# A change to a kernel

A Trainium2 kernel in Tile. Each change is traced through the code before it is run; then its result is given, and at the end why.

## The inputs

From the reference program:

~~~python
D_MODEL = 1024
BATCH = 1
SEQ = 1024
DEPTH = 2
CHUNK = 64
N_META = 16
EPS = 1e-6
GLA_HEADS = 4
GLA_DV = D_MODEL // 2 // GLA_HEADS
GLA_DK = GLA_DV // 2
GLA_LOWRANK = 16
GLA_TAU = 16.0
FOX_DH = 64
FOX_HEADS = D_MODEL // 2 // FOX_DH
Q_BLOCK = 128
FORGET_BIAS_INIT = 4.0
D_FF = 128 * (-(-8 * D_MODEL // (3 * 128)))
CONV_W = 3
GLA_WIDTH = GLA_HEADS * GLA_DV
FOX_WIDTH = FOX_HEADS * FOX_DH
MIX_WIDTH = GLA_WIDTH + FOX_WIDTH
IN_SIZES = (GLA_HEADS * GLA_DK, GLA_HEADS * GLA_DK, GLA_WIDTH, GLA_WIDTH, GLA_LOWRANK,
            FOX_WIDTH, FOX_WIDTH, FOX_WIDTH, FOX_HEADS)
N_IN = sum(IN_SIZES)
kernel_name = "hymba_style_gla_fox_convffn_streaming"
_drawn_inputs = setup_inputs
def setup_inputs(seed: int = 0) -> dict:
    key = jax.random.key(seed)
    ks = jax.random.split(key, 16)
    def nrm(k, shape, scale):
        return jax.random.normal(k, shape, jnp.float32) * scale
    return {
        'x': nrm(ks[0], (BATCH, SEQ, D_MODEL), 1.0),
        'meta_tokens': nrm(ks[1], (N_META, D_MODEL), 1.0),
        'attn_norm': 1.0 + nrm(ks[2], (DEPTH, D_MODEL), 0.02),
        'w_in': nrm(ks[3], (DEPTH, D_MODEL, N_IN), D_MODEL ** -0.5),
        'w_alpha_up': nrm(ks[4], (DEPTH, GLA_LOWRANK, GLA_HEADS * GLA_DK), GLA_LOWRANK ** -0.5),
        'b_alpha': nrm(ks[5], (DEPTH, GLA_HEADS * GLA_DK), 0.1),
        'b_forget': FORGET_BIAS_INIT + nrm(ks[6], (DEPTH, FOX_HEADS), 0.5),
        'gla_norm': 1.0 + nrm(ks[7], (DEPTH, GLA_WIDTH), 0.02),
        'fox_norm': 1.0 + nrm(ks[8], (DEPTH, FOX_WIDTH), 0.02),
        'w_out': nrm(ks[9], (DEPTH, MIX_WIDTH, D_MODEL), MIX_WIDTH ** -0.5),
        'ffn_norm': 1.0 + nrm(ks[10], (DEPTH, D_MODEL), 0.02),
        'w_up': nrm(ks[11], (DEPTH, D_MODEL, 2 * D_FF), D_MODEL ** -0.5),
        'conv_w': nrm(ks[12], (DEPTH, CONV_W, 2 * D_FF), CONV_W ** -0.5),
        'conv_b': nrm(ks[13], (DEPTH, 2 * D_FF), 0.02),
        'w_down': nrm(ks[14], (DEPTH, D_FF, D_MODEL), D_FF ** -0.5),
        'final_norm': 1.0 + nrm(ks[15], (D_MODEL,), 0.02),
    }
def setup_inputs(seed=0):
    import zlib
    import numpy as np
    out = dict(_drawn_inputs(seed))
    spreads = {}
    factors = {'gla_norm': 5.837,
     'fox_norm': 3.224,
     'ffn_norm': 3.241,
     'conv_b': 3.03,
     'final_norm': 2.872}
    for name, (base, spread) in spreads.items():
        noise = np.random.default_rng([zlib.crc32(name.encode()), seed]).standard_normal(out[name].shape)
        drawn = base * np.exp(spread * noise) if base else spread * noise
        out[name] = __import__('jax').numpy.asarray(drawn.astype(out[name].dtype))
    for name, factor in factors.items():
        out[name] = (out[name] * factor).astype(out[name].dtype)
    return out
~~~

## The kernel

This version passes the check below. Parts that the changes do not touch are left out, as marked.

~~~python
from contextlib import ExitStack
import numpy as np
import concourse.bass as bass
import concourse.tile as tile
from concourse import mybir
from concourse._compat import with_exitstack
from concourse.masks import make_identity
F32 = mybir.dt.float32
F32R = mybir.dt.float32r
BF16 = mybir.dt.bfloat16
AF = mybir.ActivationFunctionType
ALU = mybir.AluOpType
AX = mybir.AxisListType
PSUM = bass.MemoryType.PSUM
DRAM = bass.MemoryType.DRAM
D = 1024
SEQ = 1024
DEPTH = 2
META = 16
T = META + SEQ
KD = D // 128
NFF = 22
EPS = 1e-6
BIG = 3.0e38
CH = [(0, 400), (400, 384), (784, 256)]
CH_LAST = [(8, 392), (400, 384), (784, 256)]
CH_OUT = [(16, 512), (528, 256), (784, 256)]
CTILES = [(0, 4), (4, 7), (7, 9)]
FT, NT, FIRST = 116, 9, 112
CH_FOX = [(0, 344), (344, 348), (692, 348)]
SCORES = [(0, 460), (460, 464), (924, 116)]
LOW = 924
P_BUFS = 3
NSLOT = 33
M_GK, M_GQ, M_GV, M_GR, M_REM, M_FQ, M_FK, M_FV, M_WO, M_UP = 0, 2, 4, 8, 12, 13, 17, 21, 25, 33
N_M = M_UP + 2 * NFF
V_AN, V_FN, V_BA, V_CW, V_CB, V_GN, V_XN, V_BF = 0, 8, 16, 18, 150, 194, 198, 202
NV = 203
# ... lines 39 to 44 stand in the diff
FEED = 2
N_DMA_SUM = 5
class Slots:
    def __init__(self):
        self.free = []
        self.lent = []
    def add(self, pool, n, prefix):
        ids = [(pool, f"{prefix}{i}") for i in range(n)]
        self.free += ids
        return ids
    def drop(self, ids):
        for i in ids:
            self.free.remove(i)
    def get(self, dtype, name, shape=(128, T), first=()):
        id = next((i for i in self.free if i in first), None) or next(i for i in self.free if i not in self.lent)
        self.free.remove(id)
        pool, tag = id
        t = pool.tile(list(shape), dtype, tag=tag, name=name)
        return Slot(t, id)
    def put(self, *slots):
        for s in slots:
            self.free.append(s.id)
class Slot:
    def __init__(self, t, id):
        self.t, self.id = t, id
    def __getitem__(self, i):
        return self.t[i]
class Rings:
    def __init__(self, pool):
        self.pool, self.next, self.stream = pool, {}, False
        self.tags = [{"raw": range(4), "lo": range(4, 7), "hi": range(7, 10)},
                     {"raw": range(2), "hi": range(2, 6), "lo": range(6, 10)}]
    def leave_stream(self):
        age = {}
        for t, ids in self.tags[True].items():
            i = self.next.get((t, True), 0)
            age[t] = [ids[(i + k) % len(ids)] for k in range(len(ids))]
            self.next.pop((t, False), None)
        (r0, r1), (h0, h1, h2, h3), (l0, l1, l2, l3) = age["raw"], age["hi"], age["lo"]
        self.tags[False] = {"raw": [r0, r1, l0, l1], "hi": [h0, h2, h3], "lo": [h1, l2, l3]}
        self.stream = False
    def tile(self, shape, dtype, tag, name, bufs=None):
        key = tag, self.stream
        i = self.next.get(key, 0)
        self.next[key] = i + 1
        ids = self.tags[self.stream][tag]
        return self.pool.tile(shape, dtype, tag=f"w{ids[i % len(ids)]}", name=name)
class PsumTags:
    def __init__(self, tags):
        self.tags = tags
    def tile(self, shape, dtype, tag, name):
        pool, tag, bufs = self.tags[tag]
        return pool.tile(shape, dtype, tag=tag, name=name, bufs=bufs)
class Work:
    def __init__(self):
        self.q, self.left, self.boxes, self.debt = [], 0.0, [], 0.0
    def after(self, box):
        i = self.boxes.index(box) + 1
        return self.boxes[i] if i < len(self.boxes) else None
    def add(self, gen, cost):
        self.q.append(gen)
        self.left += cost
    def run(self, us):
        us += self.debt
        while us > 0 and self.q:
            try:
                c = next(self.q[0])
                us -= c
                self.left -= c
            except StopIteration:
                self.q.pop(0)
        self.debt = us if self.q else 0.0
    def drain(self):
        self.run(1e9)
        self.debt = 0.0
def mm_us(n):
    return max(n / 2400.0, 0.107) + 0.0025
class Kern:
    def __init__(self, ctx, tc, hT0, wm, wd, vec, wau, out):
        self.tc, self.nc, self.ctx = tc, tc.nc, ctx
# ... lines 125 to 141 left out
        self.slots = Slots()
        self.slots.add(ctx.enter_context(tc.tile_pool(name="slots", bufs=1)), NSLOT, "s")
        dp = ctx.enter_context(tc.tile_pool(name="dr", bufs=1, space=DRAM))
# ... lines 145 to 149 left out
        self.cd = dp.tile([8, T], F32, name="cd")
# ... lines 151 to 155 left out
    def weights(self, src, slots=None, keep=None, vec=False):
# ... lines 157 to 159 left out
        if slots:
            HI, LO = slots
        for k0 in range(0, nk, 4):
# ... lines 163 to 165 left out
            if slots:
# ... lines 167 to 190 left out
    def stream(self, tiles):
        ahead = None
        for i, (src, f) in enumerate(tiles):
            w = ahead if ahead is not None else self.weights(src)
            ahead = self.weights(tiles[i + 1][0]) if i + 1 < len(tiles) else None
# ... lines 196 to 206 left out
    def unit(self, pp, box, src, ks, xs, c0, n, evac, feed=()):
# ... lines 208 to 228 left out
    def add_tile(self, work, pp, src, xs, chunks, evac, ks=range(KD), w=None, feed=None, vec=False):
# ... lines 230 to 235 left out
    def dense3(self, pp, w, xs, chunks, evac):
        pss = [pp.tile([128, 512], F32, tag="mm", name="mm") for _ in chunks]
# ... lines 238 to 244 left out
    def inv_rms(self, out, total, y0, a, count, pin=False, view=lambda x: x):
        nc = self.nc
        log = lambda: nc.scalar.activation(view(y0), total, AF.Ln, scale=1.0 / count, bias=self.eps[:total.shape[0], :])
# ... lines 248 to 263 left out
    def norm_begin(self, tp, gain):
        s = self.slots
# ... lines 266 to 288 left out
    def norm_scale(self, nm, pp, c0, n, tag="mm"):
# ... lines 290 to 318 left out
    def log_sigmoid(self, dst, tmp, x, b, one):
        nc = self.nc
        nc.scalar.activation(tmp, x, AF.Abs, bias=b)
        nc.scalar.activation(tmp, tmp, AF.Exp, scale=-1.0)
        nc.scalar.activation(tmp, tmp, AF.Ln, bias=one)
        nc.vector.tensor_scalar(out=dst, in0=x, scalar1=b, scalar2=0.0, op0=ALU.add, op1=ALU.min)
        nc.vector.tensor_tensor(out=dst, in0=dst, in1=tmp, op=ALU.subtract)
    def head(self, tiles, pp, nm, feed):
        s = self.slots
# ... lines 328 to 333 left out
        for j, (c0, n) in enumerate(CH):
            for t, (src, evac) in enumerate(tiles):
                if j == 0:
                    pair = [s.get(F32R, "wl", (128, KD, 128)) for _ in range(2)] if t else None
# ... lines 338 to 373 left out
    def gla_products(self, lyr, p, gp, pp, nm, g):
        nc = self.nc
        s = self.slots
# ... lines 377 to 379 left out
        g["gv"] = [s.get(F32, "gv", (128, 8, 128)) for _ in range(2)]
# ... lines 381 to 396 left out
    def gv_store(self, gv, gvm, hh):
        nc = self.nc
        def st(t0, nt, src, meta):
# ... lines 400 to 403 left out
        return st
    def to_natural(self, pp, src, c0, n, store):
        nc = self.nc
        t0, t1 = CTILES[[c for c, _ in CH].index(c0)]
# ... lines 408 to 417 left out
    def gla_decay(self, lyr, p, gp, pp, g):
# ... lines 419 to 432 left out
        nc.vector.tensor_tensor(out=Br, in0=Ar[:, :, 63:64].to_broadcast([128, 16, 64]), in1=Ar,
                                op=ALU.subtract)
        nc.vector.tensor_tensor(out=B[:, 0:META], in0=A[:, META - 1:META].to_broadcast([128, META]),
# ... lines 436 to 440 left out
    def gla_steps(self, lyr, p, gp, pp, g, fill):
# ... lines 442 to 445 left out
        for (c0, n), (t0, t1) in zip([(0, META), (META, 384)] + CH[1:], [(0, 1), (1, 4)] + CTILES[1:]):
# ... lines 447 to 486 left out
            for hh in range(2):
# ... lines 488 to 496 left out
                nc.vector.tensor_tensor(out=on[:rows, :nt, :], in0=ps,
                                        in1=y0.unsqueeze(2).to_broadcast([rows, nt, 128]), op=ALU.mult)
# ... lines 499 to 509 left out
        self.slots.put(gk, gq, *gv)
    def fox_products(self, lyr, p, work, sp, pp, nm, q):
        nc = self.nc
        s = self.slots
# ... lines 514 to 519 left out
        q["Vm"] = Vm = self.vmp.tile([FT, 2, 2, 64], F32R, tag="Vm", name="Vm", bufs=2)
# ... lines 521 to 540 left out
        def natural(vt, c0, n):
            t0 = 3 * [c for c, _ in CH_FOX].index(c0)
            tr = pp.tile([128, 4, 128], F32, tag="tr", name="tr")
            for j in range(3):
                o = self.start_of(t0 + j) - c0
                nc.tensor.transpose(tr[:FT, j, :], vt[:, o:o + FT], self.ident[:])
            nt = min(3, NT - 1 - t0)
            for e in range(2):
                d = slice(64 * e, 64 * e + 64)
                self.split(V[e][:FT, t0:t0 + nt, 0, :], V[e][:FT, t0:t0 + nt, 1, :], tr[:FT, :nt, d])
                if nt < 3:
                    self.split(Vm[:, e, 0, :], Vm[:, e, 1, :], tr[:FT, 2, d])
# ... lines 553 to 558 left out
    def fox_free(self, q):
        self.slots.put(*q["qA"], *q["kA"], *q["kL"], *q["V"])
    def gr_products(self, lyr, h, work, ap, pp, nm, dst=None):
        nc = self.nc
        def ev(ps, c0, n):
# ... lines 564 to 572 left out
            nc.scalar.activation(y, e, AF.Ln, bias=self.ones[:, 0:1])
# ... lines 574 to 583 left out
    def rows_of(i):
        return FT if i else FIRST
    @staticmethod
    def start_of(i):
        return FIRST + FT * (i - 1) if i else 0
    def fox_scores(self, e, i, q, cb, den, ap, pp):
        nc = self.nc
        rows = self.rows_of(i)
        kend = self.start_of(i) + rows
        qs = slice(kend - rows, kend)
        m = ap.tile([128, 3], F32, tag="m", name="m", bufs=4)
        Ps = []
        for c0, n in SCORES:
            if c0 >= kend:
                break
            k1 = min(c0 + n, kend)
            n = k1 - c0
            S = pp.tile([128, 512], F32, tag="S", name="S")
            nc.tensor.matmul(S[:rows, :n], q["qA"][e][:, qs], q["kA"][e][:, c0:k1], start=True, stop=False)
            nc.tensor.matmul(S[:rows, :n], q["qA"][e][:, qs], q["kL"][e][:, c0:k1], start=False, stop=True)
            ci = len(Ps)
            if ci == 0:
                P = ap.tile([128, LOW], F32, tag="P", name="P", bufs=P_BUFS)
            elif ci == 2:
                P = ap.tile([FT, FT], F32, tag="Ps", name="Ps", bufs=2)
            x = P[:rows, c0:k1] if ci < 2 else P[:rows, :n]
            nc.vector.tensor_tensor_reduce(out=x, in0=S[:rows, :n], in1=cb[:rows, c0:k1],
                                           scale=1.0, scalar=(BIG if ci == 0 else m[:rows, ci - 1:ci]),
                                           op0=ALU.add, op1=ALU.min, accum_out=m[:rows, ci:ci + 1])
            Ps.append(P)
        nch = len(Ps)
        low = m[:rows, nch - 1:nch]
        d2 = ap.tile([128, 2], F32, tag="d2", name="d2", bufs=2) if nch == 3 else None
        x = Ps[0][:rows, :min(kend, LOW)]
        nc.scalar.activation(x, x, AF.Exp, scale=-1.0, bias=low, accum_out=(den if nch < 3 else d2[:rows, 0:1]))
        if nch == 3:
            x = Ps[2][:rows, :rows]
            nc.scalar.activation(x, x, AF.Exp, scale=-1.0, bias=low, accum_out=d2[:rows, 1:2])
            nc.vector.tensor_tensor(out=den, in0=d2[:rows, 0:1], in1=d2[:rows, 1:2], op=ALU.add)
        return Ps
    def fox_transposes(self, i, ci, P, PT, qoff, pp):
        nc = self.nc
        rows = self.rows_of(i)
        id_ = self.ident[:rows, :rows]
        tr = pp.tile([128, 4, 128], F32, tag="S" if ci == 2 else "tr", name="tr")
        qs = slice(qoff, qoff + rows)
        if ci == 2:
            nc.tensor.transpose(tr[:FT, 0, :FT], P[:FT, :FT], id_)
            self.split(PT[2][:, 0, :], PT[2][:, 1, :], tr[:FT, 0, :FT])
            return
        nt = min(4 * ci + 4, i + 1) - 4 * ci
        for j in range(nt):
            t = 4 * ci + j
            o, w = self.start_of(t), FT if i else FIRST
            nc.tensor.transpose(tr[:w, j, :rows], P[:rows, o:o + w], id_)
        self.split(PT[ci][:w, :nt, 0, qs], PT[ci][:w, :nt, 1, qs], tr[:w, :nt, :rows])
    def fox_av(self, e, tiles, q, PT, avs, pp, part):
        nc = self.nc
        if part == 0:
            PT["av"] = pp.tile([128, 256], F32, tag="av", name="av")
        av = PT["av"]
        last = tiles[-1]
        width = FT * (len(tiles) - 1) + self.rows_of(last)
        for t in range(4 * part, min(4 * part + 4, last + 1)):
            a = 0 if t <= tiles[0] else FT
            for i in range(2):
                if t == NT - 1:
                    w, x = q["Vm"][:, e, :, :], PT[2][:, i, :]
                else:
                    r = self.rows_of(t)
                    w, x = q["V"][e][:r, t, :, :], PT[part][:r, t - 4 * part, i, a:width]
                nc.tensor.matmul(av[:, a:width], w.rearrange("p a b -> p (a b)"), x,
                                 start=(t == 0 and i == 0), stop=(t == last and i == 1))
        if last < 4 * part + 4:
            nc.scalar.copy(avs[:, e, :width], av[:, :width])
    def fox_fold(self, tiles, avs, den, ap, pp):
        nc = self.nc
        nt = len(tiles)
        rows = self.rows_of(tiles[0])
        fo = pp.tile([128, 2, 2, 2, 64], F32, tag="S", name="fo")
        for ti in range(nt):
            for e in range(2):
                w = rows
                nc.tensor.transpose(fo[:w, ti, e].rearrange("p a b -> p (a b)"),
                                    avs[:, e, FT * ti:FT * ti + w], self.ident[:])
        f = ap.tile([128, 2, 2, 64], F32, tag="ff", name="ff", bufs=1)
        nc.scalar.copy(f[:rows, :nt], fo[:rows, :nt, :, 0])
        nc.vector.tensor_tensor(out=f[:rows, :nt], in0=fo[:rows, :nt, :, 1], in1=f[:rows, :nt], op=ALU.add)
        sq = fo[:, :, :, 0]
        nc.scalar.activation(sq[:rows, :nt], f[:rows, :nt], AF.Square)
        vv, d2, y0, a = (ap.tile([128, 2, 2], F32, tag=f"f{x}", name=f"f{x}", bufs=1)[:rows, :nt] for x in "vdya")
        nc.vector.scalar_tensor_tensor(out=d2, in0=den[:rows, :nt], scalar=64.0 * EPS,
                                       in1=den[:rows, :nt], op0=ALU.mult, op1=ALU.mult)
        nc.vector.tensor_reduce(out=vv, in_=sq[:rows, :nt], axis=AX.X, op=ALU.add)
        nc.vector.tensor_tensor(out=vv, in0=vv, in1=d2, op=ALU.add)
        fl = (lambda x: x) if nt == 2 else (lambda x: x[:, 0, :])
        self.rsqrt(fl(y0), fl(vv), fl(y0), fl(a), scale=1.0 / 64)
        for ti in range(nt):
            nc.vector.tensor_tensor(out=f[:rows, ti], in0=f[:rows, ti],
                                    in1=y0[:, ti, :].unsqueeze(2).to_broadcast([rows, 2, 64]), op=ALU.mult)
        return f
    def fox_store(self, lyr, p, tiles, on, ap, pp, mix):
        nc = self.nc
        n = FT * (len(tiles) - 1) + self.rows_of(tiles[-1])
        tr = pp.tile([128, 4, 128], F32, tag="S", name="tr")
        trf = tr[:].rearrange("p a b -> p (a b)")
        for ti in range(len(tiles)):
            w = self.rows_of(tiles[ti])
            nc.tensor.transpose(trf[:, FT * ti:FT * ti + w],
                                on[:w, ti].rearrange("p a b -> p (a b)"), self.ident[:w, :w])
        c0 = self.start_of(tiles[0])
        if mix is not None:
            self.split(mix[0][:, c0:c0 + n], mix[1][:, c0:c0 + n], trf[:, :n], self.v(lyr, V_XN, p))
            return
        st = ap.tile([128, 2 * FT], F32, tag="fst", name="fst", bufs=1)
        nc.scalar.mul(st[:, :n], trf[:, :n], self.v(lyr, V_XN, p))
        nc.gpsimd.dma_start(self.mixd[4 + p][:, c0:c0 + n], st[:, :n])
    def fox(self, lyr, ap, pp, qs, plan, mix3):
        nc = self.nc
        groups = ((7, 8), (5, 6), (3, 4), (1, 2), (0,))
        steps = [(p, g, e, ti) for p in range(4) for g in range(5) for e in range(2)
                 for ti in reversed(range(len(groups[g])))]
        first = [steps.index((p, 0, 0, 1)) for p in range(4)]
        starts = [f + 4 for f in first] + [first[3] + 8, len(steps) + 8]
        cbs, state, due = {}, {}, {}
        work, p_next = plan(-1), 0
        def at(slot, kind, f):
            due.setdefault((slot, kind), []).append(f)
# ... lines 712 to 717 stand in the diff
                if 0 < p_next < 4:
                    self.fox_free(qs[p_next - 1])
                work = plan(p_next)
                p_next += 1
            fill_us = work.left / max(starts[p_next] - n, 1)
            for kind in ('av0', 'T0'):
                run(n, kind)
            if n < len(steps):
                p, g, e, ti = steps[n]
# ... lines 727 to 749 stand in the diff
            run(n, "store")
            run(n, "fold")
            for c in parts:
                run(n, "av" + c)
# ... lines 754 to 760 stand in the diff
        x = cb[:rows, q0:q0 + rows]
        self.nc.gpsimd.tensor_tensor(out=x, in0=x, in1=self.mask[:rows, :rows], op=ALU.add)
    def fox_schedule(self, lyr, at, n, p, e, ti, i, tiles, Ps, st, q, ap, pp, mix3):
        PT = st[e]
        def T_(ci, P):
            def f():
                if ti == len(tiles) - 1 and ci == 0:
                    for key in range(2):
                        PT[key] = ap.tile([FT, 4, 2, 2 * FT], F32R, tag=f"PT{key}", name=f"PT{key}", bufs=1)
                    if i == NT - 1:
                        PT[2] = ap.tile([FT, 2, FT], F32R, tag="PT2", name="PT2", bufs=1)
                self.fox_transposes(i, ci, P, PT, FT * ti, pp)
            return f
        for ci, P in enumerate(Ps):
            at(n + 2, f"T{ci}", T_(ci, P))
        if ti == len(tiles) - 1:
            PT["nch"] = len(Ps)
        if ti:
            return
        def av(ci):
            def f():
                if e == 0 and ci == 0:
                    one = len(tiles) == 1
                    st["avs"] = ap.tile([128, 2, FT if one else 2 * FT], F32, tag="av1" if one else "avs",
                                        name="avs", bufs=1)
                self.fox_av(e, tiles, q, PT, st["avs"], pp, ci)
            return f
        def fold():
            st["on"] = self.fox_fold(tiles, st["avs"], st["den"], ap, pp)
        def store():
            self.fox_store(lyr, p, tiles, st["on"], ap, pp, mix3() if p == 3 else None)
        for ci in range(PT["nch"]):
            at(n + 3, f"av{ci}", av(ci))
        if e == 1:
            at(n + 4, "fold", fold)
            at(n + 6, "store", store)
    def attention(self, lyr, nm, hsrc, chunks, feed):
        tc, nc, s = self.tc, self.nc, self.slots
        with tc.tile_pool(name=f"aps{lyr}", bufs=2, space=PSUM, reuse_waits="tile") as pp2, \
                tc.tile_pool(name=f"aps1{lyr}", bufs=1, space=PSUM, reuse_waits="tile") as pp1, \
                tc.tile_pool(name=f"vm{lyr}", bufs=2, reuse_waits="tile") as self.vmp:
            pp = PsumTags({"mm": (pp2, "mm", 2), "S": (pp1, "S", 5), "tr": (pp1, "S", 5), "av": (pp1, "av", 1)})
            qs = [{} for _ in range(4)]
            self.vt_bufs = 3
            with tc.tile_pool(name=f"gla{lyr}", bufs=1, reuse_waits="tile") as gp:
                nm["tp"] = gp
                fd = feed(self.wm[lyr, M_REM])
                self.reset = gp.tile([128, T], BF16, name="reset")
                nc.gpsimd.memset(self.reset[:], 1.0)
                nc.gpsimd.memset(self.reset[:, 0:1], 0.0)
                nc.gpsimd.memset(self.reset[:, META:T].rearrange("p (c t) -> p c t", t=64)[:, :, 0:1], 0.0)
                wau = gp.tile([32, 256], F32, name="wraw")
                nc.gpsimd.memset(wau[:], 0.0)
                nc.gpsimd.dma_start(wau[0:16], self.wau_d[:, lyr, :])
                self.wau = gp.tile([96, 256], F32R, name="wau")
                self.stack(self.wau, wau[:], 64, 32)
                rem = gp.tile([96, T], F32R, tag="rem", name="rem")
                lc = gp.tile([128, T], F32, tag="A", name="lc")
                ls = gp.tile([128, T], F32, tag="B", name="ls")
                lr = slice(32, 40)
                def ev_rem(ps, c0, n):
                    r = self.norm_scale(nm, pp, c0, n)
                    t = gp.tile([40, 400], F32, tag="rt", name="rt", bufs=2)[:, :n]
                    nc.scalar.copy(t, ps[64:104])
                    nc.vector.tensor_tensor(out=t, in0=ps[0:40], in1=t, op=ALU.add)
                    nc.vector.tensor_tensor(out=t, in0=t, in1=r[0:40], op=ALU.mult)
                    self.stack(rem[:, c0:c0 + n], t[0:32], 32, 64)
                    self.log_sigmoid(ls[lr, c0:c0 + n], lc[lr, c0:c0 + n], t[lr],
                                     self.v(lyr, V_BF, 0, lr), self.ones[lr, 0:1])
                    if c0 + n == T:
                        nc.vector.tensor_tensor_scan(out=lc[lr, :], data0=self.ones[lr, 0:1].to_broadcast([8, T]),
                                                     data1=ls[lr, :], initial=0.0, op0=ALU.mult, op1=ALU.add)
                        nc.gpsimd.dma_start(self.cd[:], lc[lr, :])
                work = Work()
                add = lambda tiles: [self.add_tile(work, pp, src, nm["x"], CH, ev) for src, ev in tiles]
                g = [{"rem": rem}, {"rem": rem}]
                tiles = [(self.wm[lyr, M_REM], ev_rem)] + self.gla_products(lyr, 0, gp, pp, nm, g[0])
                self.head(tiles[:3], pp, nm, fd)
                self.wp.stream = True
                if fd:
                    fd["end"]()
                add(tiles[3:])
# ... lines 843 to 848 left out
                self.fox_products(lyr, 0, work, gp, pp, nm, qs[0])
# ... lines 850 to 853 left out
            with tc.tile_pool(name=f"att{lyr}", bufs=2, reuse_waits="tile") as ap, \
                    tc.tile_pool(name=f"lent{lyr}", bufs=1, reuse_waits="tile") as lp:
                s.lent = s.add(lp, 2, f"a{lyr}_")
                box = {}
                KORD = (4, 5, 0, 1, 2, 3, 6)
                def plan(p):
# ... lines 860 to 862 left out
                    if p < 3:
                        self.fox_products(lyr, p + 1, w, ap, pp, nm, qs[p + 1])
# ... lines 865 to 895 left out
                self.fox(lyr, ap, pp, qs, plan, lambda: box["mix"][KD - 1])
# ... lines 897 to 943 left out
    def ffn_up(self, lyr, mix, hT, pp, fw, halves, o0, during_last):
        nc, s = self.nc, self.slots
# ... lines 946 to 954 left out
        X = {}
        def operand(x):
            X[x] = [[s.get(F32R, f"x{x}", (128, 2, 520)) for _ in range(2)] for _ in range(2)]
        def put(x, k, src, lo=None):
            hi_, lo_ = (X[x][i][k // 2].t[:, k % 2, :W] for i in range(2))
            nc.scalar.copy(hi_, src)
            (lo or nc.vector).tensor_tensor(out=lo_, in0=src, in1=hi_.bitcast(F32), op=ALU.subtract)
# ... lines 962 to 978 left out
        gt, dd = half_slot("gt"), [half_slot("dd") for _ in range(2)]
# ... lines 980 to 1097 left out
        before = {1: second_half, 2: make_t2, 7: make_t3, 8: make_n4, 10: make_t1, 12: make_b22}
        st = {}
        def conv(hb, idx):
            t = s.get(F32, "cv")
            cw = lambda i: self.v(lyr, V_CW, 44 * i + idx)
            nc.scalar.activation(t[:, o0:T], hb[:, o0:T], AF.Identity, scale=cw(2), bias=self.v(lyr, V_CB, idx))
# ... lines 1104 to 1110 left out
        def evacuate(j, p):
            q = st[j]
            add = lambda out, ps: nc.vector.tensor_tensor(out=two(out), in0=used(ps), in1=two(out), op=ALU.add)
# ... lines 1114 to 1128 left out
            elif p == 3:
# ... lines 1130 to 1139 left out
                del st[j]
# ... lines 1141 to 1143 left out
        for i, (j, p) in enumerate(seq):
# ... lines 1145 to 1147 left out
            q = st.setdefault(j, {})
# ... lines 1149 to 1162 left out
    def prepare(self, halves, acts, X):
        nc, s = self.nc, self.slots
        W = halves[2]
        own = slice(halves[0], T)
        get = lambda name, dt=F32: s.get(dt, name, (128, 2, 520))
        ahead = []
        def load_act(j):
            t = s.get(F32, "st")
            nc.sync.dma_start(t[:, own], self.actd[j][:, own])
            return t
        def load(j0, m, h):
            t = get("st")
# ... lines 1175 to 1209 left out
                def put(p, src):
                    hi = get(f"x{p}", F32R)
                    lo = get(f"x{p}", F32R) if m == 2 else hi
                    h, l = (hi[:, :m, :W], lo[:, :m, :W]) if m == 2 else (hi[:, 0:1, :W], hi[:, 1:2, :W])
                    self.split(h, l, src[:, :m, :W])
                    X[g0][p].append(([hi, lo] if m == 2 else [hi], h, l))
# ... lines 1216 to 1246 left out
    def pump(self, n, keep=0):
        s = self.slots
# ... lines 1249 to 1251 left out
    def down_blocks(self, lyr, g0, ng, X, pp, fw, halves, after):
        nc, s = self.nc, self.slots
# ... lines 1254 to 1261 left out
        raws, ops, st = {}, [], {}
# ... lines 1263 to 1267 left out
        def evacuate(j, p):
            q = st[j]
            add = lambda out, ps: nc.vector.tensor_tensor(out=two(out), in0=ps[:, :, :n], in1=two(out), op=ALU.add)
# ... lines 1271 to 1286 left out
            elif p == 3:
# ... lines 1288 to 1290 left out
                del st[j]
        def run():
            for i, (j, p) in enumerate(seq):
                ensure(i + AHEAD)
                q = st.setdefault(j, {})
# ... lines 1296 to 1301 left out
                for k in range(nk):
                    _, hi, lo = X[p][k // 2]
# ... lines 1304 to 1307 left out
                if j == NP - 1:
                    for held, _, _ in X.pop(p):
# ... lines 1310 to 1316 left out
    def ffn_down(self, lyr, pp, fw, halves, acts, X, ids):
        nc, s = self.nc, self.slots
# ... lines 1319 to 1331 left out
        def plain(kind, g0, ng, m, w, nxt):
# ... lines 1333 to 1336 left out
            if kind == "n" and m == 0:
                going.extend(s.get(F32, "do") for _ in range(3))
# ... lines 1339 to 1366 left out
        def fetch(tiles):
            if len(ahead) < len(tiles):
                _, g0, ng, m = tiles[len(ahead)]
                ahead.append(self.weights(self.wd[lyr, m][:, g0:g0 + ng, :]))
        def run():
            blocks = None
            for i, part in enumerate(parts):
# ... lines 1374 to 1382 left out
                for k, t in enumerate(part):
                    for _ in range(2):
# ... lines 1385 to 1399 left out
    def down_last(self, lyr, hT, pp, dchunks, acts, at_end, es):
        nc, s = self.nc, self.slots
        g0, ng = LAST
        w, held = [], []
        for m in range(KD):
            if m % 2 == 0:
                pair = [s.get(F32R, "wl", (128, 2, 4, 128), es) for _ in range(2)]
# ... lines 1407 to 1435 left out
    def last_chunk(self, nm, hT, w, a, pp, c0, n, before, scalings):
        nc = self.nc
        h0, late = hT[0][:, c0:c0 + n], []
        banks = [pp.tile([128, 512], F32, tag="mm", name="mm")[:, :n] for _ in range(KD)]
# ... lines 1440 to 1471 left out
    def final(self, nm, src, c0, n):
        nc = self.nc
        def one(k):
            t = self.slots.get(F32, "ot")
# ... lines 1476 to 1479 left out
            self.slots.put(t)
        return [lambda k=k: one(k) for k in range(KD)]
    def run(self):
        tc, nc, s = self.tc, self.nc, self.slots
        nm = self.norm_begin(None, lambda k: self.v(0, V_AN, k))
        def feed(src):
            land = [s.get(F32, "hin") for _ in range(KD)]
# ... lines 1487 to 1497 left out
        for lyr in range(DEPTH):
# ... lines 1499 to 1503 left out
            acts, X = {}, {g0: {p: [] for p in range(1, 8)} for kind, g0, _ in GROUPS if kind == "s"}
# ... lines 1505 to 1507 left out
            with tc.tile_pool(name=f"ffn{lyr}", bufs=1, reuse_waits="tile") as fp, \
                    tc.manual_schedule(engines={mybir.EngineType.PE}):
                ids = s.add(fp, 6, f"e{lyr}_")
                with tc.tile_pool(name=f"ups{lyr}", bufs=1, space=PSUM, reuse_waits="tile") as pp, \
                        tc.tile_pool(name=f"up{lyr}", bufs=7, reuse_waits="tile") as fw:
# ... lines 1513 to 1515 left out
                with tc.tile_pool(name=f"dps{lyr}", bufs=8, space=PSUM, reuse_waits="tile") as pp, \
                        tc.tile_pool(name=f"down{lyr}", bufs=1, reuse_waits="tile") as dp:
                    ids += s.add(dp, 3 if last else 4, f"d{lyr}_")
# ... lines 1519 to 1575 left out
~~~

## The check

Each version is built for the chip and then run in the instruction-level simulator with its race detector on. The run must end, and the outputs must be finite and agree with the reference within bounds. A version can fail by a data race, a semaphore race, a deadlock, NaN or inf, wrong values, a read of memory that it has not written, or a refusal by the build. The simulator fills memory that was never written with NaN and refuses most reads of bytes that still belong to an earlier tile. Tile gives a tile its slot at its first write; tiles of one tag take their slots in the order in which the code first writes them, while other ready work may be reordered; a deadlock over slots is found when the kernel is built.

## Change 1, to the kernel above

~~~diff
--- before.py
+++ after.py
@@ -39,6 +39,7 @@
 V_FIN = DEPTH * NV
 GROUPS, LAST = (("n", 0, 3), ("s", 3, 8), ("r", 11, 4), ("r", 15, 4)), (19, 3)
 HALVES, HALVES_LAST, HALVES_OUT = (0, 520, 520), (8, 524, 516), (16, 528, 512)
+NFEW, FEW_AT = FIRST + 2 * FT, FIRST + 5 * FT
 AHEAD = 4
 FIRST_OPS = {2: 2, 7: 5}
 NSPLIT = 4
@@ -712,6 +713,12 @@
         def run(slot, kind):
             for f in due.pop((slot, kind), ()):
                 f()
+        def load_bias(p, e):
+            cb = cbs[p, e] = self.slots.get(F32, "cb")
+            nc.sync.dma_start(cb[:, :T], self.cd[2 * p + e:2 * p + e + 1, :].to_broadcast([128, T]))
+            self.fox_mask(cb, NT - 1)
+        def bias(i):
+            return few if e == 0 and i < 3 else cbs[p, e]
         for n in range(len(steps) + 8):
             if p_next < 5 and n == starts[p_next]:
                 work.drain()
@@ -727,23 +734,28 @@
                 tiles = groups[g]
                 i = tiles[ti]
                 rows = self.rows_of(i)
+                if n == 0:
+                    load_bias(0, 0)
                 if g == 0 and e == 0 and ti == 1:
                     if p:
-                        self.slots.put(*cbs[p - 1])
-                    cbs[p] = [self.slots.get(F32, "cb") for _ in range(2)]
-                    for x in range(2):
-                        nc.sync.dma_start(cbs[p][x][:, :T],
-                                          self.cd[2 * p + x:2 * p + x + 1, :].to_broadcast([128, T]))
-                        self.fox_mask(cbs[p][x], NT - 1)
+                        self.slots.put(cbs[p - 1, 1])
+                    load_bias(p, 1)
+                if (g, e, ti) == (1, 1, 0):
+                    few = cbs[p, 1][:, FEW_AT:FEW_AT + NFEW]
+                    nc.sync.dma_start(few, self.cd[2 * p:2 * p + 1, 0:NFEW].to_broadcast([128, NFEW]))
+                if (g, e, ti) == (3, 0, 1):
+                    self.slots.put(cbs[p, 0])
+                    if p < 3:
+                        load_bias(p + 1, 0)
                 if e == 0 and ti == len(tiles) - 1:
                     state[p, g] = {"den": ap.tile([128, 2, 2], F32, tag="den", name="den", bufs=3)}
                 st = state[p, g]
                 if ti == len(tiles) - 1:
                     st[e] = {}
                 with self.tc.high_priority(8):
-                    Ps = self.fox_scores(e, i, qs[p], cbs[p][e], st["den"][:rows, ti, e:e + 1], ap, pp)
+                    Ps = self.fox_scores(e, i, qs[p], bias(i), st["den"][:rows, ti, e:e + 1], ap, pp)
                 if i:
-                    self.fox_mask(cbs[p][e], i - 1)
+                    self.fox_mask(bias(i - 1), i - 1)
                 self.fox_schedule(lyr, at, n, p, e, ti, i, tiles, Ps, st, qs[p], ap, pp, mix3)
             parts = [c for c in "12" if (n, "av" + c) in due or (n, "T" + c) in due]
             work.run(fill_us / (1 + len(parts)))
@@ -754,7 +766,7 @@
                 run(n, "T" + c)
                 work.run(fill_us / (1 + len(parts)))
         work.drain()
-        self.slots.put(*cbs[3])
+        self.slots.put(cbs[3, 1])
         self.fox_free(qs[3])
     def fox_mask(self, cb, i):
         rows, q0 = self.rows_of(i), self.start_of(i)
~~~

### Trace

1. The hunks in order.
   - Constants: `NFEW = FIRST + 2 * FT` = 112 + 232 = 344, and `FEW_AT = FIRST + 5 * FT` = 112 + 580 = 692.
   - Helpers in `fox`: `load_bias(p, e)` takes one slot, DMAs one row of `cd` into it and masks tile 8. `bias(i)` chooses `few` or `cbs[p, e]`. The keys of `cbs` become pairs.
   - Step body: the double load at the start of p becomes a load of head 1. Head 0 is loaded at n == 0 and then at (3,0,1) of the previous p. `few`, at (1,1,0), puts head 0's first 344 columns into head 1's slot.
   - `fox_scores` and `fox_mask` take `bias(...)`.
   - Tail: only `cbs[3, 1]` is put back.
   - No semaphore, PSUM tag or pool is touched.

2. Step numbering. `groups = ((7, 8), (5, 6), (3, 4), (1, 2), (0,))`, two heads and reversed `ti` give 4·4 + 2 = 18 steps per p. The offsets within p, as (e, i), are: 0 (0,8), 1 (0,7), 2 (1,8), 3 (1,7), 4 (0,6), 5 (0,5), 6 (1,6), 7 (1,5), 8 (0,4), 9 (0,3), 10 (1,4), 11 (1,3), 12 (0,2), 13 (0,1), 14 (1,2), 15 (1,1), 16 (0,0), 17 (1,0). The test (1,1,0) matches offset 7, and (3,0,1) matches offset 12. Each matches once per p.

3. Names and scope. `few`, `p` and `e` are assigned in `fox`, so `bias` reads them as closure variables at call time. The comprehensions for `steps` and `first` keep their own `p`. `load_bias` has its own parameters. Could `few` be read before assignment? It is needed only for e == 0 with index below 3. The first such use is `self.fox_mask(bias(i - 1), i - 1)` at offset 9 (i = 3, index 2), two steps after the assignment at offset 7. Both module constants use `FIRST` and `FT`, defined above them. Closed.

4. Does `few` overwrite columns that head 1 still needs? The write is columns 692 to 1035 of `cbs[p, 1]`, inside T = 1040. Head 1 after the DMA begins with i = 5 at offset 7: `kend = start_of(5) + 116` = 576 + 116 = 692, so it reads 0 to 691. Later tiles end at 576, 460 and lower. The masks for head 1 from then on are tile 4 (460 to 575) and below. The earlier reader, i = 6 at offset 6, reads 0 to 807 and overlaps. It comes earlier in the code on the same tile, so Tile orders the DMA after that read. The tile 8 mask on 924 to 1039 and the tile 7 and 6 masks are also earlier writes of that tile. The boundary is exact and leaves no shared column.

5. Does `few` hold the right values? The source is `self.cd[2 * p:2 * p + 1, 0:NFEW]`, row 2p, which is head e = 0, the row that `load_bias(p, 0)` reads with `2 * p + e`. The width 344 is `start_of(2) + 116` = 228 + 116, the end of tile 2. All three low tiles have `kend` of at most 344, under the first score chunk of 460, so `fox_scores` reads `cb[:rows, 0:k1]` with k1 = 344, 228 or 112. Nothing goes past the end of `few`, and every byte read was written by the DMA.

6. Are the causal masks applied to the buffer that is later read?
   - Offset 8, i = 4: `bias(3)` is `cbs[p, 0]`, and tile 3 is masked there. Offset 9 scores i = 3 with `cbs[p, 0]`.
   - Offset 9 then masks `bias(2)` = `few`, columns 228 to 343 of it. Offset 12 scores i = 2 with `few`.
   - Offset 12 masks tile 1 in `few` (112 to 227), and offset 13 scores i = 1.
   - Offset 13 masks tile 0 (0 to 111), and offset 16 scores i = 0.
   For e = 1 every choice is `cbs[p, 1]`. Tile 8 is masked in `load_bias` for both heads, and head 0's tiles 7, 6, 5 and 4 are masked in `cbs[p, 0]` at offsets 0, 1, 4 and 5. No mask goes to the wrong copy, and no tile is masked twice.

7. Is `cbs[p, 0]` still in use when offset 12 puts it back? The last score that reads it is offset 9. Its last mask, of tile 3, was at offset 8. From offset 12, head 0 scores only i = 2, 1, 0, all through `few`. The deferred functions in `fox_schedule` capture `Ps`, `PT`, `q` and `st`, never a bias. `put` precedes the call to `load_bias(p + 1, 0)`, whose assignment goes to key (p+1, 0). The key (p, 0) is not read again. The put is after the last access.

8. Is `cbs[p - 1, 1]`, which holds `few`, put too early? It goes back at offset 0 of p. The last read of `few` was offset 16 of p - 1, and the last read of head 1 was offset 17. Both come earlier in the code, so the new owner's first write waits on them. At p = 3, offset 12 puts (3,0) without a load, and the tail puts (3,1). Over one layer that is eight gets and eight puts.

9. Can `get` find no slot, or can the lent slots be disturbed? At n = 0 two slots are taken, as in the old first step. Every later get follows a put with no `work.run` between them, and the returned slot was not lent, since `get` without `first` skips `self.lent`. At most two biases are live, so other users find at least as many free slots as before. The order of the free list shifts, but only among equal-sized `s` tags.

10. Could the new slot waits form a cycle? The DMA of `load_bias(p + 1, 0)` waits for its slot's former accessors. If that slot is the one just returned, those accessors are its own load, the tile 8 mask made with it, and scores and masks of offsets 0 to 9. None depends on the new load. The slot may instead be the head of the free list, whose former users are partly in lines left out, so their timing is not traced. The printed `put` calls follow their last uses in code order. The sync queue thus waits only on earlier work, and nothing printed points forward.

11. Ordering of the DMA itself. The DMA page of the Trainium skill says a DMA that reads what an earlier one wrote needs the earlier completion semaphore, since a shared queue does not order them. `few` reads `self.cd`, a DRAM tile written by `nc.gpsimd.dma_start(self.cd[:], lc[lr, :])`, so Tile tracks that pair and supplies the wait. The next layer's write of `cd` comes after the last `few` read at p = 3, offset 7, a tracked write-after-read. The destination is written once per element, and only the source repeats, which that page allows. The readers of `few`, on VectorE and GpSimd, reach it through the same tile object, so they wait for the DMA as well.

12. Operand legality. `few` is an SBUF access pattern of 128 partitions and 344 fp32 columns. It starts at byte 2768, a multiple of 4. In `tensor_tensor_reduce` it is `in1` beside a PSUM `in0`, so there is one PSUM input. In `fox_mask` GpSimd touches SBUF only, starting at partition 0. Slicing `few[:rows, a:b]` slices a sliced pattern, as `t[lr]` does elsewhere. SBUF use does not grow.

13. Weighing. No fault was met. The riskiest new access is the DMA into columns 692 to 1035 of a slot that head 1 still reads. It is closed by `kend = self.start_of(i) + rows`, which gives 692 at i = 5. The second risk, the mask going to the abandoned copy for tile 2, is closed by `self.fox_mask(bias(i - 1), i - 1)`. The residual doubt is the altered slot rotation against left-out lines. The forecast is that this version passes.

Verdict before the run: it passes the check (chance of passing: 92 in 100).

### Result

The version passed the check.

## Why change 1 passed

A near version was refused by the build:

~~~text
ValueError: Not enough space for pool "lent0" with 8.125 kb per partition, max_allocated=0 in MemoryType.SB. There was 5.46875 kb per partition left
  Pool allocated at kernel.py:864
  line 1581, in kernel: kernel_body(tc, *args)
~~~

From that version to this one (the hunks that bear on the fault; 2 others are left out):

~~~diff
--- before.py
+++ after.py
@@ -40,5 +40,5 @@
 GROUPS, LAST = (("n", 0, 3), ("s", 3, 8), ("r", 11, 4), ("r", 15, 4)), (19, 3)
 HALVES, HALVES_LAST, HALVES_OUT = (0, 520, 520), (8, 524, 516), (16, 528, 512)
-NFEW = FIRST + 2 * FT
+NFEW, FEW_AT = FIRST + 2 * FT, FIRST + 5 * FT
 AHEAD = 4
 FIRST_OPS = {2: 2, 7: 5}
@@ -714,10 +714,10 @@
             for f in due.pop((slot, kind), ()):
                 f()
-        def load_bias(p):
-            cbs[p] = [self.slots.get(F32, "cb") for _ in range(2)]
-            for x in range(2):
-                nc.sync.dma_start(cbs[p][x][:, :T], self.cd[2 * p + x:2 * p + x + 1, :].to_broadcast([128, T]))
-                self.fox_mask(cbs[p][x], NT - 1)
-        few = []
+        def load_bias(p, e):
+            cb = cbs[p, e] = self.slots.get(F32, "cb")
+            nc.sync.dma_start(cb[:, :T], self.cd[2 * p + e:2 * p + e + 1, :].to_broadcast([128, T]))
+            self.fox_mask(cb, NT - 1)
+        def bias(i):
+            return few if e == 0 and i < 3 else cbs[p, e]
         for n in range(len(steps) + 8):
             if p_next < 5 and n == starts[p_next]:
@@ -736,14 +736,16 @@
                 rows = self.rows_of(i)
                 if n == 0:
-                    load_bias(0)
-                if e == 0 and ti == len(tiles) - 1:
-                    if g == 1:
-                        few[:] = [ap.tile([128, NFEW], F32, tag=f"few{x}", name="few", bufs=1) for x in range(2)]
-                        for x in range(2):
-                            nc.sync.dma_start(few[x][:], self.cd[2 * p + x:2 * p + x + 1, 0:NFEW].to_broadcast([128, NFEW]))
-                    if g == 3:
-                        self.slots.put(*cbs[p])
-                        if p < 3:
-                            load_bias(p + 1)
+                    load_bias(0, 0)
+                if g == 0 and e == 0 and ti == 1:
+                    if p:
+                        self.slots.put(cbs[p - 1, 1])
+                    load_bias(p, 1)
+                if (g, e, ti) == (1, 1, 0):
+                    few = cbs[p, 1][:, FEW_AT:FEW_AT + NFEW]
+                    nc.sync.dma_start(few, self.cd[2 * p:2 * p + 1, 0:NFEW].to_broadcast([128, NFEW]))
+                if (g, e, ti) == (3, 0, 1):
+                    self.slots.put(cbs[p, 0])
+                    if p < 3:
+                        load_bias(p + 1, 0)
                 if e == 0 and ti == len(tiles) - 1:
                     state[p, g] = {"den": ap.tile([128, 2, 2], F32, tag="den", name="den", bufs=3)}
~~~

The pass rests on head 0's narrow copy sitting in columns that head 1 no longer uses. `few = cbs[p, 1][:, FEW_AT:FEW_AT + NFEW]` covers columns 692 to 1035. It is issued just before head 1's tile 5, whose `kend` is 576 + 116 = 692, and every later tile of that head ends lower. One step earlier, tile 6 still reads up to 808. The read and the overwrite are of the same tile, and Tile orders such pairs. `bias(i - 1)` sends the masks of tiles 2, 1 and 0 to the copy that is later scored.

The near version kept two new tiles, `ap.tile([128, NFEW], F32, tag=f"few{x}", ...)`. Each takes 344 × 4 = 1376 bytes per partition, 2752 in all. The message says that "lent0" needs 8.125 KiB, two 1040-column fp32 slots (8320 bytes), with 5.46875 KiB (5600 bytes) left. The shortfall is 2720 bytes. Dropping the two tiles gives 8352 bytes, 32 more than needed. Borrowing the dead tail of head 1's bias prevents that refusal. The deciding rule, that pools must fit per partition, comes from the message; the reuse bound comes from the code.

On a chip. No chip run of this version is shown, and a pass in the simulator leaves that open.

The trace in hindsight. The forecast was right. Step 4 decided it: tile 5 reads columns 0 to 691, and `few` starts at 692. Steps 6 and 7 close the other two risks, the mask's target and the early `put`. Step 12's "SBUF use does not grow" holds: the diff opens no tile beyond the slots, though the near message shows how little room there is. Step 10 rested on left-out lines for the former users of a slot, and step 9 left the shifted free list equally open. The pass settles both for the build and the simulated run.

To carry over. When a change parks a second buffer in the tail of a live tile, compute the end column of every read still to come in code order against the buffer's first column, and follow each later mask to the copy that is read. Where it adds tiles instead, sum their bytes per partition against the room left for the pools.
